# A change to a kernel

A Trainium2 kernel in raw Bass. Each change is traced through the code before it is run; then its result is given, and at the end why.

## The inputs

From the reference program:

~~~python
D_MODEL = 1024
BATCH = 1
SEQ = 128
DEPTH = 2
DEC_BATCH = 1
DEC_SEQ = 256
PAST_LEN = 128
GRID_W = 64
EPS = 1e-6
ROPE_BASE = 10000.0
N_EVEN = (DEPTH + 1) // 2
N_ODD = DEPTH // 2
DA_HEADS = 4
DA_DIM = 64
DA_WIDTH = DA_HEADS * 2 * DA_DIM
Q_BLOCK = 128
GLA_HEADS = 4
GLA_DK = 64
GLA_DV = 128
GLA_WIDTH = GLA_HEADS * GLA_DV
GLA_GATE_RANK = 16
GLA_TAU = 16.0
GLA_CHUNK = 64
MIX_WIDTH = DA_WIDTH + GLA_WIDTH
IN0_WIDTHS = (2 * DA_HEADS * DA_DIM, 2 * DA_HEADS * DA_DIM, DA_HEADS * 2 * DA_DIM,
              GLA_HEADS * GLA_DK, GLA_HEADS * GLA_DK, GLA_HEADS * GLA_DV, GLA_HEADS * GLA_DV,
              2 * GLA_GATE_RANK)
IN0_WIDTH = sum(IN0_WIDTHS)
S5_GROUP_CH = 16
S5_GROUPS = D_MODEL // S5_GROUP_CH
S5_P = 64
PEER_HEADS = 8
PEER_NKEYS = 128
PEER_N = PEER_NKEYS * PEER_NKEYS
PEER_QDIM = 256
PEER_TOPK = 16
PEER_TOKEN_BLOCK = 128
kernel_name = "hybrid_diffusion_prefix_step"
F32 = jnp.float32
~~~

The reference program's inputs, by name, type and shape:

~~~text
x_prompt: float32 [1, 128, 1024]
x_sample: float32 [1, 256, 1024]
cache_da_k: float32 [1, 1, 128, 8, 64]
cache_da_v: float32 [1, 1, 128, 4, 128]
state_gla: float32 [1, 1, 2, 4, 64, 128]
state_s5: float32 [1, 1, 2, 64, 64, 2]
c: float32 [1, 1024]
c_ctx: float32 [1024]
ada_w: float32 [2, 1024, 6144]
ada_b: float32 [2, 6144]
norm_g: float32 [2, 2, 1024]
final_norm_g: float32 [1024]
mix0_w_in: float32 [1, 1024, 3104]
mix0_w_out: float32 [1, 1024, 1024]
da_lam: float32 [1, 4, 64]
da_subln_g: float32 [1, 128]
gla_gate_up: float32 [1, 2, 16, 256]
gla_gate_bias: float32 [1, 2, 256]
gla_norm_g: float32 [1, 128]
s5_w_in: float32 [1, 1024, 1024]
s5_a_re: float32 [1, 2, 64, 64]
s5_a_im: float32 [1, 2, 64, 64]
s5_log_dt: float32 [1, 2, 64]
s5_b_re: float32 [1, 2, 64, 64, 16]
s5_b_im: float32 [1, 2, 64, 64, 16]
s5_c_re: float32 [1, 2, 64, 16, 64]
s5_c_im: float32 [1, 2, 64, 16, 64]
s5_d: float32 [1, 1024]
s5_w_out: float32 [1, 1024, 2048]
peer_w_query: float32 [2, 1024, 2048]
peer_sub_keys: float32 [2, 8, 2, 128, 128]
peer_u: float32 [2, 16384, 1024]
peer_v: float32 [2, 16384, 1024]
~~~

## The kernel

This version passes the check below. Parts that the changes do not touch are left out, as marked.

~~~python
import math
from contextlib import ExitStack
import numpy as np
import concourse.bass as bass
from concourse import mybir
from concourse.alu_op_type import AluOpType as ALU
ACT = mybir.ActivationFunctionType
F32 = mybir.dt.float32
F32R = mybir.dt.float32r
F16 = mybir.dt.float16
I32 = mybir.dt.int32
U32 = mybir.dt.uint32
X_AXIS = mybir.AxisListType.X
P = 128
D = 1024
KC = D // P
T = 384
TP = 128
NT = T // P
# ... lines 20 to 23 left out
NCH = T // CHUNK
PH = 8
TOPK = 16
NKEYS = 128
# ... lines 28 to 30 left out
EARLY_MODS = 2 * KC
# ... lines 32 to 40 left out
def constants():
# ... lines 42 to 61 left out
    row = (pos // 64).astype(np.float32)[:, None] * inv
# ... lines 63 to 67 left out
class Stage:
    def __init__(self, nc, sems, name):
        self.nc, self.sems, self.name, self.mem = nc, sems, name, ExitStack()
# ... lines 71 to 74 left out
    def sb(self, name, shape, dt=F32):
        return self.mem.enter_context(self.nc.sbuf_tensor(f"{self.name}_{name}", shape, dt))
    def ps(self, name, shape):
        return self.mem.enter_context(self.nc.psum_tensor(f"{self.name}_{name}", shape, F32))
    def sem(self, name):
        return self.sems.new(f"{self.name}_{name}")
class Semaphores:
    def __init__(self, nc):
        self.nc, self.taken = nc, []
# ... lines 84 to 90 left out
class Steps:
    def __init__(self, eng, sem, base=0):
        self.eng, self.sem, self.base, self.n = eng, sem, base, 0
# ... lines 94 to 105 left out
def modulation(nc, sems, cx, d, sp5, y, first):
    NW = 3
    N = EARLY_MODS // 4
    with Stage(nc, sems, "mod") as s:
        w = s.sb("w", [P, NW, KC, 512])
        bias, cond, sg, row = s.sb("bias", [P, EARLY_MODS]), s.sb("cond", [P, KC, 2]), s.sb("sg", [P, KC, 2]), s.sb("row", [P, NW, 512])
# ... lines 112 to 115 left out
        small, loaded = s.sem("small"), [s.sem(f"w{i}_loaded") for i in range(NW)]
        sig, silu, final = s.sem("sigmoid"), s.sem("silu"), s.sem("final_g_loaded")
        xloaded, squared, added, meant, rooted = (s.sem(x) for x in ("x_loaded", "squared", "squares_added", "meant", "rooted"))
        summed, copied, turned, stored = s.sem("summed"), s.sem("copied"), s.sem("turned"), s.sem("stored")
        own, cleared = s.sem("dve"), s.sem("rows_cleared")
        with nc.Block() as block:
            @block.sync
            def _(sp):
                sp.dma_start(cond[:], d["cond"]).then_inc(small, 16)
                sp.dma_start(sp5.raw[:], d["s5_par"]).then_inc(sp5.loaded, 16)
                sp.dma_start(sp5.h0[:], d["state_s5"]).then_inc(sp5.loaded, 16)
                sp.dma_start(cx.const[:], d["consts"][:, 0:C_KEEP]).then_inc(small, 16)
                sp.dma_start(bias[:], d["ada_b"][:, 0, 0:EARLY_MODS]).then_inc(small, 16)
                sp.dma_start(normg[:], d["norm_g"][:, 0]).then_inc(small, 16)
# ... lines 130 to 141 left out
            def _(pe):
                def turn(i):
                    pe.wait_ge(copied, i + 1)
                    if i >= NW:
                        pe.wait_ge(stored, i - NW + 1)
# ... lines 147 to 164 left out
            def _(act):
                act.wait_ge(cleared, 1)
                act.wait_ge(small, 64)
                nc.scalar.activation(sg[:], cond[:], ACT.Sigmoid).then_inc(sig, 1)
                sp5.curves(act)
                for i in range(N):
# ... lines 171 to 173 left out
                    nc.scalar.activation(row[0:2, i % NW], acc[0:2, i % NW, :], ACT.Copy).then_inc(copied, 1)
# ... lines 175 to 184 left out
            def _(dve):
                st = Steps(dve, own)
                nc.vector.memset(row[:], 0.0).then_inc(cleared, 1)
                st.done(nc.vector.memset(cx.ones[:], 1.0))
                st.done(nc.vector.memset(cx.eps[:], EPS))
                dve.wait_ge(small, 64)
# ... lines 191 to 195 left out
                def columns(i):
                    dve.wait_ge(turned, i + 1)
                    nc.vector.tensor_tensor(cx.modT[:, 4 * i:4 * i + 4, :],
                                            tr[:, i % NW].rearrange("p (b c) -> p b c", b=4)[:, :, 0:2],
                                            bias[:, 4 * i:4 * i + 4].unsqueeze(2).to_broadcast([P, 4, 2]), ALU.add).then_inc(stored, 1)
# ... lines 201 to 226 left out
                dve.wait_ge(stored, N)
# ... lines 228 to 230 left out
class First:
    N, SPLIT = 3, 2
    def __init__(self, nc, s, raw, tiles):
        self.nc, self.raw, self.tiles = nc, raw, tiles
        self.hi, self.lo = s.sb("hi", [P, self.SPLIT, KC, P]), s.sb("lo", [P, self.SPLIT, KC, P])
        self.loaded, self.high, self.split = [s.sem(f"w{i}_loaded") for i in range(self.N)], s.sem("high"), s.sem("split")
    def load(self, sp, i):
        sp.dma_start(self.raw[i], self.tiles[i]).then_inc(self.loaded[i], 16)
# ... lines 239 to 244 left out
class S5Tables:
    KEPT = KC * 5 * 8 * 8 + KC * 8 + 4 * 64
    ROT = 2 * 64 * 32
    def __init__(self, s, rotations):
        n = self.KEPT + (self.ROT if rotations else 0)
        self.all = s.sb("tab", [P, n])[:]
        self.at = 0
        self.wt = self.take(KC * 3 * QP * CH, "p (q r g s) -> p q r g s", q=KC, r=3, g=QP)
        self.vt = self.take(KC * 2 * QP * CH, "p (q r g s) -> p q r g s", q=KC, r=2, g=QP)
        self.mag8 = self.take(KC * QP, "p (q g) -> p q g", q=KC)
        self.z0 = self.take(2 * NPD, "p (r n) -> p r n", r=2)
        self.last = self.take(2 * NPD, "p (r n) -> p r n", r=2)
        self.stored = s.sem("tab_stored")
        if rotations:
            self.E = self.take(self.ROT, "p (r n m) -> p r n m", r=2, n=NPD)
# ... lines 260 to 263 left out
class S5Chain:
    TWO_PI_HI, TWO_PI_LO = 6.28125, 2 * math.pi - 6.28125
    ROUND = 1.5 * 2.0 ** 23
    def __init__(self, nc, s, tab):
        self.nc, self.tab = nc, tab
        self.raw, self.h0 = s.sb("raw", [P, 3, NPD]), s.sb("h0", [P, 2, NPD])
        self.dt, self.th, self.kk, self.r, self.s2, self.sn = (s.sb(n, [P, NPD]) for n in ("dt", "th", "kk", "r", "s2", "sn"))
        self.lr, self.li, self.den, self.t1, self.t2, self.mag, self.magc, self.inv = (
            s.sb(n, [P, NPD]) for n in ("lr", "li", "den", "t1", "t2", "mag", "magc", "inv"))
        self.rot, self.coef, self.r8 = s.sb("rot", [P, 2, NPD]), s.sb("coef", [P, 2, NPD]), s.sb("r8", [P, 2, 2, NPD])
        self.LP = s.sb("LP", [P, 2, NPD, 2 * MID + 2])
        self.ta, self.tb = s.sb("ta", [P, NPD * CS // 2]), s.sb("tb", [P, NPD * CS // 2])
        self.loaded, self.curved, self.asked, self.made = (s.sem(f"s5_{x}") for x in ("loaded", "curves", "asked", "made"))
        self.own, self.n, self.cur = s.sem("s5_dve"), 0, 0
# ... lines 278 to 280 left out
    def curves(self, act):
# ... lines 282 to 288 left out
        nc.scalar.activation(self.tab.mag8.rearrange("p q d -> p (q d)"), self.t2[:], ACT.Exp, scale=float(CH)).then_inc(self.curved, 1)
# ... lines 290 to 309 left out
    def small(self):
# ... lines 311 to 361 left out
    def rotations(self, dve, m, end):
        E, r8 = self.tab.E, self.r8
        both = lambda a: (a[:, 0], a[:, 1])
        while m < end:
# ... lines 366 to 369 left out
            part = tuple(a[:, 0:NPD * m].rearrange("p (n m) -> p n m", m=m) for a in (self.ta, self.tb))
# ... lines 371 to 400 left out
    def inner(self, dve, dr):
# ... lines 402 to 407 left out
        part = tuple(a[:, 0:NPD * CH // 2].rearrange("p (q j m) -> p q j m", q=KC, m=CH) for a in (self.ta, self.tb))
# ... lines 409 to 416 left out
def norm(nc, sems, cx, name, hi, lo, layer=0, which=0, m=None, gate=None, final=None):
    with Stage(nc, sems, name) as s:
        sq, root, rstd, h = s.sb("sq", [P, KC, T]), s.sb("root", [P, T]), s.sb("rstd", [P, T]), s.sb("h", [P, KC, T])
        ss = s.ps("ss", [P, T])
        ready, squared, summed, rooted, own, stored = (s.sem(x) for x in ("x_ready", "squared", "summed", "rooted", "dve", "stored"))
        with nc.Block() as block:
# ... lines 423 to 429 left out
            def _(act):
                for k in range(KC):
                    act.wait_ge(ready, k + 1)
# ... lines 433 to 436 left out
            def _(dve):
                st = Steps(dve, own)
                if m is None:
                    dve.sem_inc(ready, KC)
                else:
                    for k in range(KC):
# ... lines 443 to 447 left out
                        ins.then_inc(ready, 1)
# ... lines 449 to 451 left out
                dve.wait_ge(ready, KC)
                st.done(nc.vector.tensor_tensor(h[:], cx.x[:], rstd[:].unsqueeze(1).to_broadcast([P, KC, T]), ALU.mult))
                st.settle()
                for k in range(KC):
                    if final is not None:
                        nc.vector.tensor_scalar(h[:, k], h[:, k], cx.finalg[:, k:k + 1], None, ALU.mult).then_inc(stored, 1)
# ... lines 458 to 466 left out
            if final is not None:
                @block.sync
                def _(sp):
                    sp.wait_ge(stored, KC)
                    sp.dma_start(final, h[:]).then_inc(ready, 16)
                    sp.wait_ge(ready, KC + 16)
class Norm:
    def __init__(self, nc, s, cx, hi, lo, layer, which, sq, h, root, rstd):
        self.nc, self.cx, self.hi, self.lo, self.layer, self.which = nc, cx, hi, lo, layer, which
        self.sq, self.h, self.root, self.rstd = sq, h, root, rstd
        self.squared, self.summed, self.rooted, self.inverted = (s.sem(f"n_{x}") for x in ("squared", "summed", "rooted", "inverted"))
        self.scaled, self.shifted, self.high, self.ready = (s.sem(f"n_{x}") for x in ("scaled", "shifted", "high", "ready"))
# ... lines 479 to 503 left out
    def lows(self, dve):
        nc, cx = self.nc, self.cx
        for k in range(KC + 2):
# ... lines 507 to 511 left out
            if k >= 2:
                dve.wait_ge(self.high, k - 1)
                lo_part(nc, self.lo[:, k - 2], self.h[:, k - 2], self.hi[:, k - 2]).then_inc(self.ready, 1)
    def scales(self, dve):
# ... lines 516 to 519 left out
        for k in range(KC + 2):
            if k < KC:
                nc.vector.tensor_tensor(self.sq[:, k], cx.x[:, k], self.rstd, ALU.mult).then_inc(self.scaled, 1)
            if k >= 2:
                dve.wait_ge(self.high, k - 1)
                lo_part(nc, self.lo[:, k - 2], self.h[:, k - 2], self.hi[:, k - 2]).then_inc(self.ready, 1)
class Rows:
    AHEAD = 2
    def __init__(self, nc, s, cx, d, first, n, at, silu, ring, used):
        self.nc, self.cx, self.d, self.first, self.n, self.at = nc, cx, d, first, n, at
        self.silu, self.ring, self.spare = silu, ring, used
        self.filled, self.used = s.sem("silu_loaded"), s.sem("row_used")
        self.loaded = [s.sem(f"row{b}_loaded") for b in range(self.AHEAD)]
    def begin(self, sp, kept=True):
        sp.dma_start(self.silu, self.d["silu" if kept else "cond_rows"]).then_inc(self.filled, 16)
    def load(self, sp, i):
        if i >= self.AHEAD:
            sp.wait_ge(self.used, i - self.AHEAD + 1)
        sp.dma_start(self.ring[:, i % self.AHEAD], self.d["ada_rows"][self.first + i]).then_inc(self.loaded[i % self.AHEAD], 16)
# ... lines 539 to 549 left out
def mix_input(nc, sems, cx, d, w_dram, hi, lo, y, v, tab, chain, first):
    NW = 3
    NY, NV = 18, 8
    N, WITH = NY + NV, 2 * KC
    with Stage(nc, sems, "in0") as s:
# ... lines 555 to 560 left out
        with Stage(nc, sems, "row") as x:
            silu, ring, spare, vt = x.sb("silu", [P, 2, D]), x.sb("ring", [P, Rows.AHEAD, D]), x.sb("spare", [P, D]), x.sb("vt", [P, 2, T])
            x.sb("rest", [P, 2 * KC * T - 5 * D - 2 * T])
        loaded = [s.sem(f"w{i}_loaded") for i in range(NW)]
# ... lines 565 to 567 left out
        nm = Norm(nc, s, cx, hi, lo, 0, 0, y, h, None, None)
# ... lines 569 to 571 left out
        with nc.Block() as block:
            @block.sync
            def _(sp):
                for i in range(First.N, N):
# ... lines 576 to 578 left out
                    if i == NW + 2:
                        sp.wait_ge(nm.ready, KC)
# ... lines 581 to 586 left out
                    if i == 12:
                        sp.dma_start(cx.const0[:], d["consts"][:, C_KEEP:C_ALL]).then_inc(tables, 16)
                        sp.wait_ge(chain.made, 1)
                        sp.dma_start(d["s5_tab"], tab.all).then_inc(tab.stored, 16)
# ... lines 591 to 595 left out
                sp.wait_ge(tab.stored, 16)
                sp.wait_ge(tables, 16)
            @block.tensor
            def _(pe):
                def product(i):
                    u = i % NW
                    if i < First.SPLIT:
                        pe.wait_ge(first.split, i + 1)
# ... lines 604 to 608 left out
                    for k in range(KC):
                        if i == 0:
                            pe.wait_ge(nm.ready, k + 1)
# ... lines 612 to 628 left out
            def _(act):
                def high_part(i):
# ... lines 631 to 634 left out
                    else:
                        act.wait_ge(first.loaded[i], 16)
# ... lines 637 to 643 left out
                for i in range(N):
# ... lines 645 to 647 left out
                    else:
                        out = vt[:, (i - NY) % 2]
                        if i == NY:
                            act.wait_ge(nm.ready, KC)
# ... lines 652 to 692 left out
class Ahead:
    SIZE = 3 * 2 * KC * P + 2 * T
    RING = 3
    def __init__(self, nc, sems, layer):
        self.nc, self.layer = nc, layer
        with Stage(nc, sems, f"pq{layer}") as s:
            self.ur, self.uh, self.ul = (s.sb(x, [P, 2, KC, P]) for x in ("ur", "uh", "ul"))
            self.sum, self.last = s.sb("sum", [P, T]), s.sb("last", [P, T])
            self.loaded = [s.sem(f"q{b}_loaded") for b in range(2)]
            self.high, self.low, self.squared, self.added = (s.sem(f"q_{x}") for x in ("high", "low", "squared", "added"))
    def load(self, sp, d, b):
        src = d["w_query"][self.layer, b:b + 1]
        sp.dma_start(self.ur[:, b], src.rearrange("a p k m -> p (a k) m")).then_inc(self.loaded[b], 16)
# ... lines 706 to 722 left out
def mix_output(nc, sems, cx, d, hi, lo, first, ahead):
    NW, N = 4, KC
    with Stage(nc, sems, "out0") as s:
        s.sb("first", [P, 2 * First.SPLIT * KC * P])
# ... lines 727 to 732 left out
        loaded = [s.sem(f"w{i}_loaded") for i in range(NW)]
        high, split, summed, updated = (s.sem(x) for x in ("high", "split", "summed", "x_updated"))
        small, own = s.sem("small_loaded"), s.sem("dve")
# ... lines 736 to 738 left out
        with nc.Block() as block:
            @block.sync
            def _(sp):
                def load(i):
                    if i >= NW + First.N:
                        sp.wait_ge(split, i - NW - First.SPLIT + 1)
                    sp.dma_start(w[:, i % NW], d["w_out0"][i]).then_inc(loaded[i % NW], 16)
                load(First.N)
                rows.begin(sp)
                sp.dma_start(bias[:], d["ada_b"][:, 0, EARLY_MODS:EARLY_MODS + IN_ROWS + OUT_ROWS]).then_inc(small, 16)
                sp.dma_start(normg[:], d["norm_g"][:, 1]).then_inc(small, 16)
# ... lines 750 to 761 left out
            def _(dve):
# ... lines 763 to 779 left out
                dve.wait_ge(small, 32)
# ... lines 781 to 800 left out
            def _(pe):
                for i in range(N):
                    u = i % NW
                    if i < First.SPLIT:
                        pe.wait_ge(first.split, i + 1)
# ... lines 806 to 816 left out
            def _(act):
                def high_part(i):
                    u = i % NW
                    if i < First.N:
                        act.wait_ge(first.loaded[i], 16)
# ... lines 822 to 838 left out
def scan_output(nc, sems, cx, d, scanned, hi, lo, fin, ahead):
    NW, N = 4, 2 * KC
    with Stage(nc, sems, "out1") as s:
# ... lines 842 to 844 left out
        loaded = [s.sem(f"w{i}_loaded") for i in range(NW)]
        high, split, summed, updated = (s.sem(x) for x in ("high", "split", "summed", "x_updated"))
        gelud, ghigh, ready, sig, gated, kept = (s.sem(x) for x in ("gelu", "gelu_high", "inputs_ready", "sigmoid", "gated", "states_stored"))
        with nc.Block() as block:
# ... lines 849 to 860 left out
            def _(dve):
# ... lines 862 to 875 left out
                for k in range(KC):
# ... lines 877 to 879 left out
                    lo_part(nc, lo[:, k], g[:, k], hi[:, k]).then_inc(ready, 1)
# ... lines 881 to 894 left out
            def _(pe):
                for i in range(N):
# ... lines 897 to 904 left out
                    for k in range(KC):
                        if i == 0:
                            pe.wait_ge(ready, k + 1)
# ... lines 908 to 960 left out
def attention(nc, sems, cx, d, y, v, o, cache):
# ... lines 962 to 965 left out
    with Stage(nc, sems, "att") as s:
# ... lines 967 to 969 left out
        mx, nm, den, rd, rl = (s.sb(n, [P, 2, 2]) for n in ("mx", "nm", "den", "rd", "rl"))
# ... lines 971 to 973 left out
        loaded, out = cache.attention, s.sem("k_v_stored")
# ... lines 975 to 978 left out
        with nc.Block() as block:
# ... lines 980 to 1032 left out
            def _(dve):
# ... lines 1034 to 1043 left out
                def maxima(i):
# ... lines 1045 to 1049 left out
                    nc.vector.tensor_scalar(nm[:, i % 2], mx[:, i % 2], -SC, None, ALU.mult).then_inc(maxed, 1)
# ... lines 1051 to 1095 left out
class Caches:
    def __init__(self, s):
        self.ck, self.cv = s.sb("ck", [P, HEADS, P]), s.sb("cv", [P, 512])
        self.lp = s.sb("lp", [P, 4, 64])
        self.gu, self.gb, self.s0 = s.sb("gu", [16, 2, 256]), s.sb("gb", [P, 4]), s.sb("s0", [P, 4, P])
        self.ga, self.gg = s.sb("ga", [P, 1]), s.sb("gg", [P, 1])
        self.attention, self.gla = s.sem("att_loaded"), s.sem("gla_loaded")
    def load(self, sp, d):
        sp.dma_start(self.lp[:], d["da_lam"]).then_inc(self.attention, 16)
        sp.dma_start(self.ck[:], d["cache_k"]).then_inc(self.attention, 16)
        sp.dma_start(self.cv[:], d["cache_v"]).then_inc(self.attention, 16)
        sp.dma_start(self.gu[:], d["gate_up"]).then_inc(self.gla, 16)
        sp.dma_start(self.gb[:], d["gate_bias"]).then_inc(self.gla, 16)
        sp.dma_start(self.s0[:], d["state_gla"]).then_inc(self.gla, 16)
        sp.dma_start(self.ga[:], d["subln_g"]).then_inc(self.gla, 16)
        sp.dma_start(self.gg[:], d["gla_g"]).then_inc(self.gla, 16)
def gla(nc, sems, cx, d, y, v, oa, o, hi, lo, cache, first):
    QG, KG, LOW_ = 8, 10, 16
    X = 4
    FA, FG = 1.0 - (0.8 - 0.6 * math.exp(-0.3 * 0)), 1.0
    r = y[:, 12:16]
    with Stage(nc, sems, "gla") as s:
# ... lines 1118 to 1135 left out
        scored, masked, outed, ocopied, stored = (s.sem(x) for x in ("scored", "masked", "o_done", "o_copied", "stored"))
# ... lines 1137 to 1143 left out
        with nc.Block() as block:
            @block.sync
            def _(sp):
# ... lines 1147 to 1149 left out
                sp.dma_start(d["new_gla"], sf[:]).then_inc(stored, 16)
                sp.wait_ge(stored, 16)
# ... lines 1152 to 1243 left out
            def _(dve):
# ... lines 1245 to 1276 left out
                bc = b[:].rearrange("p x (c i) -> p x c i", c=NCH)
# ... lines 1278 to 1366 left out
            def _(act):
# ... lines 1368 to 1400 left out
                for k in range(HEADS):
                    high_part(k, oa[:, k])
                    if k == 1:
                        act.wait_ge(keyed, 1)
                        for i in range(First.SPLIT):
                            first.high_part(act, i)
# ... lines 1407 to 1416 left out
TH = NT * PH
NB = NKEYS
CT = 8
HALF = P // 2
LOW = 10
# ... lines 1422 to 1430 stand in the diff
class Plan:
    def __init__(self, fetched, groups, held, each, values, whole, deal):
        self.fetched = self.first = fetched
        self.folded = fetched == HALF
        self.tokens = T - fetched
        self.tiles = range(fetched // P, NT)
        self.chunks, self.parts = self.tokens // CT, self.tokens // HALF
        self.held, self.each, self.values = held, each, values
        self.stored = self.parts - held
        self.odd_stored = (self.parts + 1) // 2 - held
        self.spans = [range(sum(groups[:g]), sum(groups[:g + 1])) for g in range(len(groups))]
        assert self.spans[-1].stop == self.chunks
        self.last = GATED + len(groups)
        self.ring = self.last + TAIL
        self.whole_from = NB - self.ring if whole else NB
        self.fetches = [[] for _ in range(self.last + NB)]
        first = 0
        for a, b, n in deal:
            for i in range(n):
                self.fetches[self.last + a + i * (b - a) // n].append(first + i)
            first += n
# ... lines 1452 to 1458 stand in the diff
        self.plan, self.n = plan, n
    def place(self, ahead=0):
        return (self.n + ahead) % self.plan.ring
    def has(self, ahead):
        return self.n + ahead < NB
    def whole(self, ahead=0):
        return self.n + ahead >= self.plan.whole_from
# ... lines 1466 to 1500 stand in the diff
        v, (u, o) = self.nc.vector, divmod(i, self.OPS)
        q, kind, dr = u // 4, u // 2 % 2, u % 2
        b, n = q % 2, QP * CH
        half = slice(dr * QUAD, (dr + 1) * QUAD)
        shape = [P, QUAD, CH, GC]
        steps = lambda a: a.rearrange("p g (s c) -> p g s c", c=GC)
        chans = lambda k: self.bc[:, b, 2 * kind + k, half].unsqueeze(2).to_broadcast(shape)
        tables = lambda k: self.tab[:, b, (3 * kind + k) * n:(3 * kind + k + 1) * n].rearrange("p (g s) -> p g s", g=QP)[:, half].unsqueeze(3).to_broadcast(shape)
        re, im, part = steps(self.out[:, u % 2, 0]), steps(self.out[:, u % 2, 1]), steps(self.part[:])
        if o == 0:
            if u % 4 == 0:
                dve.wait_ge(self.loaded[b], 48 * (q // 2 + 1))
            if u >= 2:
                dve.wait_ge(self.stored, 16 * (u - 1))
            ins = v.tensor_tensor(re, chans(0), tables(0), ALU.mult)
        if o == 1:
            if u:
                dve.wait_ge(self.built, self.OPS * u)
            ins = v.tensor_tensor(part, chans(1), tables(1 if kind else 2), ALU.mult)
        if o == 2:
            dve.wait_ge(self.built, self.OPS * u + 2)
            ins = v.tensor_tensor(re, re, part, ALU.add)
        if o == 3:
            ins = v.tensor_tensor(im, chans(0), tables(1), ALU.mult)
        if o == 4:
            dve.wait_ge(self.built, self.OPS * u + 3)
            ins = v.tensor_tensor(part, chans(1), tables(0), ALU.mult)
        if o == 5:
            dve.wait_ge(self.built, self.OPS * u + 5)
            ins = v.tensor_tensor(im, im, part, ALU.subtract if kind else ALU.add)
        ins.then_inc(self.built, 1)
def peer(nc, sems, cx, d, layer, ahead):
    plan = PLANS[layer]
    with Stage(nc, sems, f"peer{layer}") as s:
# ... lines 1535 to 1537 left out
        s.sb("rest", [P, 2 * KC * T - D])
# ... lines 1539 to 1543 left out
class Fetch:
    def __init__(self, s, plan, layer):
        self.RING = RING_ROWS[layer]
        self.layer, self.n = layer, 2 * plan.fetched
        self.h, self.rows, odd = s.sb("fh", [P, D]), s.sb("frow", [P, self.RING, D]), s.sb("fsum", [P, D])
        self.sums = self.h[:], odd[:]
        self.index = s.sb("fidx", [P, P], U32)
        self.gate, self.act, self.weight = (s.sb(x, [P, P]) for x in ("fgate", "fact", "fw"))
        self.turned, self.copied, self.indexed, self.gated, self.moved, self.shared = (
            s.sem(f"f_{x}") for x in ("h_turned", "h_copied", "indexed", "gates", "index_moved", "gates_moved"))
        self.loaded = [s.sem(f"f_row{b}_loaded") for b in range(self.RING)]
        self.used, self.curved = s.sem("f_used"), s.sem("f_gelu")
def mix_experts(nc, s, cx, d, layer, plan, hi, lo, acc, total, ahead):
# ... lines 1557 to 1559 left out
    FROM, TOKENS, EACH, VALUES = plan.first, plan.tokens, plan.each, plan.values
    held = plan.stored * HALF
# ... lines 1562 to 1564 left out
    nm = Norm(nc, s, cx, hi, lo, layer, 1, piece[:, 0:KC], piece[:, KC:2 * KC], piece[:, 2 * KC], piece[:, 2 * KC + 1])
# ... lines 1566 to 1569 left out
    with Stage(nc, s.sems, f"ret{layer}") as x:
# ... lines 1571 to 1576 left out
        posd, bd, row = x.sb("posd", [P, T, 2], F16), x.sb("bd", [P, T, 2], F16), x.sb("row", [P, T], F16)
# ... lines 1578 to 1583 left out
        stg = x.sb("stg", [P, 2, NKEYS, HALF])
        o1, oh, ol = (x.sb(k, [P, 2, CT, P], F16) for k in ("o1", "oh", "ol"))
    with Stage(nc, s.sems, f"val{layer}") as x:
        vr, vh, vl = (x.sb(k, [P, 2, D]) for k in ("vr", "vh", "vl"))
        gr = x.sb("gr", [P, 2, plan.stored, EACH * HALF])
# ... lines 1589 to 1595 stand in the diff
        pair = x.sb("w", [P, 2, 2 * TOKENS])
        spare_vr = x.sb("more_vr", [P, VALUES - 2, D]) if VALUES > 2 else None
    edge = HALF if plan.folded else 0
    def loaded_value(n):
        return vr[:, n % VALUES] if n % VALUES < 2 else spare_vr[:, n % VALUES - 2]
    wh, wl = pair[:, :, edge:edge + TOKENS], pair[:, :, TOKENS:2 * TOKENS]
    bank = s.ps("s", [P, 2, 512])
    if layer == 0:
        silu_loaded, late_loaded, row_used = s.sem("silu_loaded"), s.sem("late_loaded"), s.sem("row_used")
        row_loaded = [s.sem(f"row{b}_loaded") for b in range(ROWS_AHEAD)]
# ... lines 1606 to 1615 left out
        s.sem(x) for x in ("gates_applied", "v_high", "v_low", "w_high", "w_low", "valued"))
    gates_dram = d["gates"]
    with nc.Block() as block:
        @block.sync
        def _(sp):
# ... lines 1621 to 1626 left out
            def gate(m):
                src = gates_dram[0:plan.stored, :, m * EACH:(m + 1) * EACH, :]
# ... lines 1629 to 1637 left out
            sp.wait_ge(nm.ready, KC)
# ... lines 1639 to 1660 left out
            def slot(z):
# ... lines 1662 to 1668 left out
                if z.has(2):
                    if (z.n + 1) % EACH == 0 and z.n + 1 + EACH < NB:
# ... lines 1671 to 1674 left out
                if layer == 0:
                    if z.n == ROWS_FROM - ROWS_AHEAD:
# ... lines 1677 to 1680 left out
                    for row in (r for r in range(LATE_MODS) if row_slot(r) - ROWS_AHEAD == z.n):
                        if row >= ROWS_AHEAD:
                            sp.wait_ge(row_used, row - ROWS_AHEAD + 1)
                        sp.dma_start(mrow[:, row % ROWS_AHEAD], d["ada_rows"][IN_ROWS + OUT_ROWS + row]).then_inc(row_loaded[row % ROWS_AHEAD], 16)
                    builds.transfers(sp, z.n)
            for n in range(NB):
# ... lines 1687 to 1693 stand in the diff
                pe.wait_ge(drained, m + 1)
                a = 0 if m < J else FROM
                o = bank[:, b, 0:T - a]
                for k in range(KC):
# ... lines 1698 to 1703 left out
                    if first:
                        pe.wait_ge(nm.ready, k + 1)
# ... lines 1706 to 1733 left out
            mm.then_inc(nm.summed, 1)
            pe.wait_ge(keys_loaded, 16)
            for j in range(J):
# ... lines 1737 to 1739 left out
                if j == 1 and plan.fetched:
                    pe.wait_ge(nm.shifted, KC)
# ... lines 1742 to 1803 left out
        def _(act):
            copy = ACT.Copy
            def high(m, b, turn, sem=uhigh):
                act.wait_ge(uload[b], turn * 16 + 16)
                act.wait_ge(scored, m + 1)
                if sem is uhigh:
# ... lines 1810 to 1828 left out
            def gates(c):
                part, at = c * CT // HALF, c * CT % HALF
                half = plan.half(part)
                if at == 0 and part >= 2:
                    if half == 0:
                        act.wait_ge(gst0, part // 2 * 16 * PIECES)
                    else:
                        act.wait_ge(gst1, part // 2 * 16)
                        act.wait_ge(gst2, part // 2 * 16 * (PIECES - 1))
# ... lines 1838 to 1844 left out
            def store_piece(c, part, k):
# ... lines 1846 to 1848 left out
                if half == 0 and k < PIECES:
                    act.dma_start(gates_dram[part][:, keys], stg[:, 0, keys]).then_inc(gst0, 16)
                elif half == 1 and k == 0:
                    act.dma_start(gates_dram[part][:, keys], stg[:, 1, keys]).then_inc(gst1, 16)
                elif half == 1 and k < PIECES:
                    act.dma_start(gates_dram[part][:, keys], stg[:, 1, keys]).then_inc(gst2, 16)
            def store_rest(part, a, b):
                act.dma_start(gates_dram[part][:, a:b], stg[:, 1, a:b]).then_inc(gst2, 16)
# ... lines 1857 to 1954 left out
        def _(dve):
            st = Steps(dve, own)
            v = nc.vector
            def best(j, half):
                x = sc if half == 0 else sc2
                for t in range(NT):
                    row = x[:, j, t] if half == 0 else x[:, j % 2, t]
                    ins = st.done(v.max(v16[:, t * PH + j // 2, j % 2, 8 * half:8 * half + 8], row))
                return st.n
            def find(j, half):
                for t in range(NT):
                    row = sc[:, j, t] if half == 0 else sc2[:, j % 2, t]
# ... lines 1967 to 1974 left out
            for j in range(J):
                dve.wait_ge(kcopied, j + 1)
                first = best(j, 0)
# ... lines 1978 to 1980 left out
                dve.wait_ge(own, first)
# ... lines 1982 to 2025 left out
            def at_least(x, a):
                row = table(a).rearrange("p (a b) -> p a b", b=2).unsqueeze(1).to_broadcast(pairs)
# ... lines 2028 to 2090 left out
            def fetched(i):
                b, k = i % ft.RING, i % plan.fetched
                row = ft.rows[:, b]
                dve.wait_ge(ft.loaded[b], 16 * (i // ft.RING + 1))
                if i < plan.fetched:
                    v.scalar_tensor_tensor(row, row, 1.0, ft.h[:], ALU.mult, ALU.mult, accum_out=ft.act[:, k:k + 1]).then_inc(ft.used, 1)
# ... lines 2097 to 2107 left out
                if k < 2:
                    v.tensor_scalar(out, row, w, None, ALU.mult).then_inc(ft.used, 1)
                else:
                    dve.wait_ge(ft.used, i - 1)
                    v.scalar_tensor_tensor(out, row, w, out, ALU.mult, ALU.add).then_inc(ft.used, 1)
# ... lines 2113 to 2161 left out
            v.memset(acc[:, 2 * plan.tiles[0]:], 0.0)
# ... lines 2163 to 2169 left out
            def modulate(row, cs):
                dve.wait_ge(row_loaded[row % ROWS_AHEAD], row // ROWS_AHEAD * 16 + 16)
                if row:
                    dve.wait_ge(row_used, row)
                else:
                    dve.wait_ge(silu_loaded, 16)
                for c in cs:
                    out = mrow[:, row % ROWS_AHEAD] if c else spare[:]
                    ins = v.scalar_tensor_tensor(out, mrow[:, row % ROWS_AHEAD], 1.0, silu[:, c], ALU.mult, ALU.mult,
                                                 accum_out=cx.modT[:, 2 * MODS - LATE_MODS + row, c:c + 1])
                if c:
                    ins.then_inc(row_used, 1)
# ... lines 2182 to 2189 left out
                st.settle()
                for h in range(2):
                    st.done(v.tensor_tensor(cx.scale[:, 1, h], one[:, h], normg[:, h].unsqueeze(2).to_broadcast([P, KC, 2]), ALU.mult))
            def slot(z):
                if z.has(1):
# ... lines 2195 to 2201 stand in the diff
                    if layer == 0:
                        builds.operations(dve, z.n)
                    if not z.whole(1):
                        value_low(z, 1)
# ... lines 2206 to 2208 left out
            for n in range(NB):
# ... lines 2210 to 2212 left out
            if plan.fetched:
                dve.wait_ge(ft.used, ft.n)
                dve.wait_ge(scored, J + NB + 2)
                st.done(v.tensor_tensor(total[:], ft.sums[0], ft.sums[1], ALU.add))
                st.settle()
def add_experts(nc, sems, cx, name, layer, plan, acc, total):
    dense = 2 * plan.tiles[0]
# ... lines 2220 to 2255 left out
CH = 8
GC = P // CH
MID = 4
NPAIR = 32
NPD = 2 * NPAIR
QUAD = 4
QP = 2 * QUAD
CP, CS = TP // CH, (T - TP) // CH
# ... lines 2264 to 2267 left out
def s5_input(nc, sems, cx, d, u, y, par):
    NW = 2
    with Stage(nc, sems, "in1") as s:
# ... lines 2271 to 2274 left out
        uq, U = s.sb("uq", [P, 2, CH, CP + CS]), s.sb("U", [CP + CS, 2, QP, CH, GC])
        acc, ss = s.ps("acc", [P, NW, 512]), s.ps("ss", [P, T])
        pa, pb = s.ps("pa", [P, 2, 512]), s.ps("pb", [P, 2, 512])
        loaded = [s.sem(f"w{i}_loaded") for i in range(NW)]
        masked, split, summed, copied = (s.sem(x) for x in ("masked", "split", "summed", "copied"))
# ... lines 2280 to 2285 stand in the diff
            return (slice(at, at + m), slice(0, m), 1) if dr == 0 else (slice(at + n + 1 - m, at + n + 1), slice(0, m), -1)
        def pre_parts(dr, at, n):
            return (slice(at + 1, at + n + 1), slice(0, n), 1) if dr == 0 else (slice(at, at + n), slice(0, n), -1)
        with nc.Block() as block:
            @block.sync
            def _(sp):
                for i in range(NW):
                    sp.dma_start(w[:, i], d["s5_w_in"][i]).then_inc(loaded[i], 16)
                sp.dma_start(E[:].rearrange("p r n m -> p (r n m)"), d["s5_tab"][:, S5Tables.KEPT:]).then_inc(tabled, 16)
# ... lines 2295 to 2304 stand in the diff
                    pe.wait_ge(split, i + 1)
                    if i >= NW:
                        pe.wait_ge(copied, i - NW + 1)
                    o = acc[:, i % NW, 0:T]
                    for k in range(KC):
                        if i == 0:
                            pe.wait_ge(nm.ready, k + 1)
# ... lines 2312 to 2315 left out
                def turn(q):
# ... lines 2317 to 2319 left out
                    for st_ in range(CH):
                        mm = pe.matmul(pa[0:CP + CS, st_ // 4, (st_ % 4) * P:(st_ % 4 + 1) * P], uq[:, q % 2, st_], cx.ident, start=True, stop=True)
                    mm.then_inc(ut, 1)
                def chunk(q):
# ... lines 2324 to 2326 left out
                    for g in range(QP):
# ... lines 2328 to 2330 left out
                nm.sums(pe, ss[:])
# ... lines 2332 to 2339 left out
            def _(act):
                def group(q):
# ... lines 2342 to 2344 left out
                    for h_ in range(2):
                        src = pa[0:CP + CS, h_, :].rearrange("k (s g c) -> k s g c", s=CH // 2, g=QP)
                        ins = nc.scalar.activation(U[:, q % 2, :, h_ * CH // 2:(h_ + 1) * CH // 2, :].rearrange("k g s c -> k s g c"), src, ACT.Copy)
# ... lines 2348 to 2354 left out
                nm.squares(act)
                nm.shifts(act, ss[:])
                for i in range(KC + 2):
# ... lines 2358 to 2362 left out
                    if i < KC:
# ... lines 2364 to 2366 left out
                        nc.scalar.activation(uq[:, i % 2], u[:, i].rearrange("p (k s) -> p s k", s=CH), ACT.Copy).then_inc(uqc, 1)
# ... lines 2368 to 2370 left out
            def _(dve):
# ... lines 2372 to 2379 left out
                def before(dr):
                    for at, n in SEQS:
                        to, fr, way = pre_parts(dr, at, n)
                        for ri in range(2):
                            m8 = par.mag8[:, :, dr * QUAD:(dr + 1) * QUAD].unsqueeze(3).to_broadcast([P, KC, QUAD, n])
# ... lines 2385 to 2390 left out
                for i in range(NW):
                    parts(i)
                for c in (0, CP + 1, SLOTS):
                    v.memset(par.uc[:, :, c:c + 1], 0.0)
                for dr, a, b, c in ((0, 0, CP + 1, SLOTS - 1), (1, CP, SLOTS - 1, CP + 1)):
# ... lines 2396 to 2414 stand in the diff
    NQ, NSTATES = KC, 14
    with Stage(nc, sems, "s5") as s:
        W, V = s.sb("W", [P, 2, 2, QP, P]), s.sb("V", [P, 2, 2, QP, P])
        wa = s.sb("wa", [P, QP, P])
        WT = s.sb("WT", [P, 2, QP, P])
        MS = s.sb("MS", [P, QP, P])
        uq, ma = s.sb("uq", [P, 2, QP, SLOTS + 1]), s.sb("ma", [P, 2, 2, QUAD, SLOTS])
        W2 = QUAD * SLOTS
# ... lines 2423 to 2425 left out
        Y, SF = s.sb("Y", [ROWS, CH, QP, GC]), s.sb("SF", [P, 2, NPD])
        tp, big, X, yp = (s.ps(n, [P, 2, 512]) for n in ("tp", "big", "X", "yp"))
# ... lines 2428 to 2433 left out
        def rot(tab, n, k):
            return tab[:, bass.ds(n, 1), k].rearrange("p a (d j) n -> p (a d) (j n)", d=2)
# ... lines 2436 to 2441 left out
        with nc.Block() as block:
            @block.sync
            def _(sp):
                def load(n, b, kind, to, sem):
                    for dr in range(2):
                        src = d["s5_wv"][bass.ds(n * 4 + (2 * kind + dr), 1)]
                        sp.dma_start(to[:, b, :, dr * QUAD:(dr + 1) * QUAD, :].rearrange("p r g m -> p r (g m)"),
                                     src.rearrange("a p r g m -> p (a r) (g m)")).then_inc(sem[b], 16)
                for b in range(2):
                    load(b, b, 0, W, wload)
                    load(b, b, 1, V, vload)
                with sp.Fori(1, NQ // 2) as i:
                    for b in range(2):
                        sp.wait_ge(product, i * 4 + (2 * b - 2))
                        load(i * 2 + b, b, 0, W, wload)
# ... lines 2457 to 2543 left out
            def _(act):
                def inputs(n, b):
                    nc.scalar.activation(uq[:, b], par.uc[:, bass.ds(n * QP, QP), :], ACT.Copy).then_inc(uqd, 1)
# ... lines 2547 to 2555 left out
                def turn_copies(n):
                    for rnd in range(4):
                        act.wait_ge(turned, n * 4 + rnd + 1)
                        ri, dr = rnd // 2, rnd % 2
                        nc.scalar.activation(WT[:, ri, dr * QUAD:(dr + 1) * QUAD, :].rearrange("p j m -> p (j m)"), tp[:, rnd % 2, :], ACT.Copy).then_inc(wtc, 1)
# ... lines 2561 to 2651 left out
class S5Parameters:
    def __init__(self, s):
        self.dskip, self.masks = s.sb("dskip", [P, KC]), s.sb("masks", [P, 2, P])
        self.tab = S5Tables(s, rotations=False)
        self.wt, self.vt, self.mag8, self.z0, self.last = self.tab.wt, self.tab.vt, self.tab.mag8, self.tab.z0, self.tab.last
        self.pre, self.post = s.sb("pre", [P, KC, 2, QP, SLOTS]), s.sb("post", [P, KC, 2, QP, SLOTS])
        self.uc = s.sb("uc", [P, 2 * NPAIR, SLOTS + 1])
def build(nc, d):
# ... lines 2660 to 2664 left out
    with Stage(nc, sems, "g") as g:
# ... lines 2666 to 2671 left out
        with Stage(nc, sems, "l0") as s:
# ... lines 2673 to 2676 left out
            with Stage(nc, sems, "s5t") as s2, Stage(nc, sems, "fw") as s3:
                tab = S5Tables(s2, rotations=True)
                chain, first = S5Chain(nc, s2, tab), First(nc, s3, [v[:, i].rearrange("p h (k c) -> p (h k) c", c=P) for i in range(NT)], d["w_in0"])
                modulation(nc, sems, cx, d, chain, y, first)
                mix_input(nc, sems, cx, d, d["w_in0"], hi, lo, y, v, tab, chain, first)
            with Stage(nc, sems, "o0") as s2:
# ... lines 2683 to 2685 left out
                with Stage(nc, sems, "fo") as s3:
                    raw = y[:, 0:KC].rearrange("p k t -> p (k t)").rearrange("p (i k c) -> p i k c", i=First.N, c=P)
                    first = First(nc, s3, [raw[:, i] for i in range(First.N)], d["w_out0"])
                gla(nc, sems, cx, d, y, v, oa, og, hi, lo, cache, first)
                mix_output(nc, sems, cx, d, hi, lo, first, ahead)
# ... lines 2691 to 2715 left out
def layouts(i):
# ... lines 2717 to 2746 left out
    bc = [i["s5_b_re"][0], i["s5_b_im"][0], i["s5_c_re"][0].transpose(0, 1, 3, 2), i["s5_c_im"][0].transpose(0, 1, 3, 2)]
    bc = np.stack([by_pair(a).reshape(P, KC, QP, GC) for a in bc], 2)
    d["s5_bc"] = np.ascontiguousarray(bc.transpose(1, 0, 2, 3, 4))
    step = np.arange(P) // GC
# ... lines 2751 to 2760 left out
def kernel(**inputs):
    import concourse.bacc as bacc
    from concourse.bass_utils import run_bass_kernel_spmd
    nc = bacc.Bacc("TRN2", target_bir_lowering=False, num_devices=1)
    arrays = layouts({k: np.asarray(v) for k, v in inputs.items()})
    d = {k: nc.dram_tensor(f"in_{k}", a.shape, F32, kind="ExternalInput").ap() for k, a in arrays.items()}
# ... lines 2767 to 2773 stand in the diff
    r = run_bass_kernel_spmd(nc, [{f"in_{k}": a for k, a in arrays.items()}], core_ids=[0]).results[0]
    y = r["out_y"].transpose(2, 1, 0).reshape(T, D)
    s5 = r["out_new_s5"].reshape(2, 64, 2, KC, 2, QUAD)
    return (
# ... lines 2778 to 2783 left out
~~~

## The check

Each version is built for the chip and then run in the instruction-level simulator with its race detector on. The run must end, and the outputs must be finite and agree with the reference within bounds. A version can fail by a data race, a semaphore race, a deadlock, NaN or inf, wrong values, a read of memory that it has not written, or a refusal by the build. The simulator fills memory that was never written with NaN and refuses most reads of bytes that still belong to an earlier tile.

## Change 1, to the kernel above

~~~diff
--- before.py
+++ after.py
@@ -1422,9 +1422,10 @@
 FIRST, HOLD, TAIL = 16, 2, 4
 GATED = FIRST + HOLD
 ROWS_AHEAD = 2
-ROWS_FROM = 6
+ROWS_FROM, ROWS_WHOLE = 6, 78
 def row_slot(row):
-    return ROWS_FROM + 2 * row
+    halves = (ROWS_WHOLE - ROWS_FROM) // 2
+    return ROWS_FROM + 2 * row if row < halves else ROWS_WHOLE + row - halves
 SOON = 32
 REST = (NKEYS - SOON) // 2
 PIECES = NKEYS // SOON
@@ -1452,7 +1453,7 @@
         assert first == 2 * fetched
     def half(self, part):
         return (part + self.parts) % 2
-PLANS = (Plan(64, [3] * 12 + [2] * 2, 0, 1, 2, False, ((0, 8, 20), (8, 92, 92), (92, NB, 16))),
+PLANS = (Plan(64, [3] * 12 + [2] * 2, 0, 1, 2, False, ((0, 8, 16), (8, 92, 88), (92, NB, 24))),
          Plan(128, [2] * 16, 1, 4, 4, True, ((0, NB, 256),)))
 class Slot:
     def __init__(self, plan, n):
@@ -1466,35 +1467,44 @@
     def turn(self, ahead):
         return (self.n + ahead) // 2
 class Builds:
-    UNITS, OPS = 4 * KC, 6
+    OPS, IN_SLOTS = 6, 6
     FROM, EACH = ROWS_FROM + 2, 2
     SIZE = 2 * 4 * 8 * 16 + 2 * 5 * 8 * 8 + 2 * 2 * 4 * P + 4 * P
-    def __init__(self, nc, s, d):
-        self.nc, self.d = nc, d
-        self.bc = s.sb("bc", [P, 2, 4, QP, GC])
-        self.tab = s.sb("tab", [P, 2, 5 * QP * CH])
-        self.out, self.part = s.sb("out", [P, 2, 2, QUAD, P]), s.sb("part", [P, QUAD, P])
+    def __init__(self, nc, s, d, first, tiles, memory=None):
+        self.nc, self.d, self.first, self.tiles, self.units = nc, d, first, tiles, 4 * tiles
+        if memory is None:
+            self.bc = s.sb("bc", [P, 2, 4, QP, GC])
+            self.tab = s.sb("tab", [P, 2, 5 * QP * CH])
+            self.out, self.part = s.sb("out", [P, 2, 2, QUAD, P]), s.sb("part", [P, QUAD, P])
+        else:
+            big, small = (a.rearrange("p k t -> p (k t)") for a in memory)
+            self.out = big[:, 0:4 * QUAD * P].rearrange("p (b r g c) -> p b r g c", b=2, r=2, g=QUAD)
+            self.bc = big[:, 4 * QUAD * P:4 * QUAD * P + 8 * QP * GC].rearrange("p (b x g c) -> p b x g c", b=2, x=4, g=QP)
+            self.tab = small[:, 0:10 * QP * CH].rearrange("p (b n) -> p b n", b=2)
+            self.part = small[:, 10 * QP * CH:10 * QP * CH + QUAD * P].rearrange("p (g c) -> p g c", g=QUAD)
         self.loaded = [s.sem(f"bc{b}_loaded") for b in range(2)]
         self.built, self.stored = s.sem("builds"), s.sem("builds_stored")
     def slot_of(self, op):
         return self.FROM + op // self.EACH
     def load(self, sp, q):
-        b, n = q % 2, QP * CH
+        b, n, g = q % 2, QP * CH, self.first + q
         if q >= 2:
             sp.wait_ge(self.built, 4 * self.OPS * (q - 1))
-        sp.dma_start(self.bc[:, b], self.d["s5_bc"][q]).then_inc(self.loaded[b], 16)
-        sp.dma_start(self.tab[:, b, 0:3 * n], self.d["s5_tab"][:, q * 3 * n:(q + 1) * 3 * n]).then_inc(self.loaded[b], 16)
-        sp.dma_start(self.tab[:, b, 3 * n:5 * n], self.d["s5_tab"][:, 3 * KC * n + q * 2 * n:3 * KC * n + (q + 1) * 2 * n]).then_inc(self.loaded[b], 16)
+        sp.dma_start(self.bc[:, b], self.d["s5_bc"][self.first + q]).then_inc(self.loaded[b], 16)
+        sp.dma_start(self.tab[:, b, 0:3 * n], self.d["s5_tab"][:, g * 3 * n:(g + 1) * 3 * n]).then_inc(self.loaded[b], 16)
+        sp.dma_start(self.tab[:, b, 3 * n:5 * n], self.d["s5_tab"][:, 3 * KC * n + g * 2 * n:3 * KC * n + (g + 1) * 2 * n]).then_inc(self.loaded[b], 16)
     def transfers(self, sp, n):
-        for q in range(KC):
+        for q in range(self.tiles):
             if n == (ROWS_FROM - 2 if q < 2 else self.slot_of(4 * self.OPS * (q - 1) - 1) + 1):
                 self.load(sp, q)
-        for u in range(self.UNITS):
+        for u in range(self.units):
             if n == self.slot_of(self.OPS * (u + 1) - 1) + 1:
-                sp.wait_ge(self.built, self.OPS * (u + 1))
-                sp.dma_start(self.d["s5_wv"][u], self.out[:, u % 2]).then_inc(self.stored, 16)
+                self.store(sp, u)
+    def store(self, sp, u):
+        sp.wait_ge(self.built, self.OPS * (u + 1))
+        sp.dma_start(self.d["s5_wv"][4 * self.first + u], self.out[:, u % 2]).then_inc(self.stored, 16)
     def operations(self, dve, n):
-        for i in range(self.UNITS * self.OPS):
+        for i in range(self.units * self.OPS):
             if self.slot_of(i) == n:
                 self.operation(dve, i)
     def operation(self, dve, i):
@@ -1589,7 +1599,7 @@
         if layer == 0:
             silu, mrow, spare = x.sb("silu", [P, 2, D]), x.sb("mrow", [P, ROWS_AHEAD, D]), x.sb("spare", [P, D])
             bias, normg, one = x.sb("bias", [P, LATE_MODS]), x.sb("normg", [P, 2, KC]), x.sb("one", [P, 2, KC, 2])
-            builds = Builds(nc, x, d)
+            builds = Builds(nc, x, d, 0, Builds.IN_SLOTS)
             x.sb("kept", [P, 2 * NKEYS * HALF - 6 * D - 2 * TOKENS - (3 + ROWS_AHEAD) * D - LATE_MODS - 6 * KC - Builds.SIZE])
         else:
             x.sb("kept", [P, 2 * NKEYS * HALF - 6 * D - 2 * plan.stored * EACH * HALF])
@@ -1687,7 +1697,7 @@
                 slot(Slot(plan, n))
             sp.wait_ge(xback, 16)
             if layer == 0:
-                sp.wait_ge(builds.stored, 16 * Builds.UNITS)
+                sp.wait_ge(builds.stored, 16 * builds.units)
         @block.tensor
         def _(pe):
             def product(m, b, low, base, whole=False, first=False):
@@ -2195,7 +2205,10 @@
                     apply(z, 1)
                     if layer == 0:
                         for row in range(LATE_MODS):
-                            if row_slot(row) in (z.n, z.n - 1):
+                            if row_slot(row) >= ROWS_WHOLE:
+                                if row_slot(row) == z.n:
+                                    modulate(row, (0, 1))
+                            elif row_slot(row) in (z.n, z.n - 1):
                                 modulate(row, (z.n - row_slot(row),))
                         if z.n == row_slot(LATE_MODS - 1) + 2:
                             modulated()
@@ -2280,6 +2293,8 @@
         tabled, kept = s.sem("rotations_loaded"), s.sem("kept_loaded")
         uqc, ut, uu, ub, ucd = (s.sem(n) for n in ("u_ordered", "u_turned", "u_grouped", "u_chunked", "uc_copied"))
         nm = Norm(nc, s, cx, hi, lo, 1, 0, y, h, root[:], rstd[:])
+        rest = Builds(nc, s, d, Builds.IN_SLOTS, KC - Builds.IN_SLOTS, (y, h[:]))
+        BESIDE = 5
         quads = lambda a: a.rearrange("p (q d j) n -> p q d j n", d=2, j=QUAD)
         def post_parts(dr, at, n):
             m = min(n + 1, CS)
@@ -2295,10 +2310,21 @@
                 sp.dma_start(par.tab.all, d["s5_tab"][:, 0:S5Tables.KEPT]).then_inc(kept, 16)
                 sp.dma_start(par.dskip[:], d["s5_d"]).then_inc(kept, 16)
                 sp.dma_start(par.masks[:], d["s5_masks"]).then_inc(kept, 16)
+                stored = 0
                 for i in range(NW, KC):
                     sp.wait_ge(split, i - NW + 1)
                     sp.dma_start(w[:, i % NW], d["s5_w_in"][i]).then_inc(loaded[i % NW], 16)
+                    if i == NW:
+                        sp.wait_ge(nm.ready, KC)
+                        for q in range(rest.tiles):
+                            rest.load(sp, q)
+                    while rest.OPS * (stored + 1) <= BESIDE * (i - 2 * NW + 1):
+                        rest.store(sp, stored)
+                        stored += 1
+                for u in range(stored, rest.units):
+                    rest.store(sp, u)
                 sp.wait_ge(kept, 48)
+                sp.wait_ge(rest.stored, 16 * rest.units)
             @block.tensor
             def _(pe):
                 def product(i):
@@ -2396,19 +2422,29 @@
                     for e in (a, b):
                         v.memset(quads4(par.pre[:].rearrange("p q r g n -> p (q r) g n"), dr)[:, :, :, e:e + 1], 0.0)
                     v.memset(quads4(par.post[:].rearrange("p q r g n -> p (q r) g n"), dr)[:, :, :, c:c + 1], 0.0)
+                def beside(i):
+                    for o in range(BESIDE * (i - NW), BESIDE * (i - NW + 1)):
+                        rest.operation(dve, o)
                 nm.scales(dve)
                 parts(2)
+                beside(2)
                 dve.wait_ge(tabled, 16)
                 dve.wait_ge(kept, 48)
                 parts(3)
                 before(0)
+                beside(3)
                 parts(4)
                 before(1)
+                beside(4)
                 parts(5)
                 behind(0)
+                beside(5)
                 parts(6)
                 behind(1)
+                beside(6)
                 parts(7)
+                for o in range(BESIDE * (KC - NW - 1), rest.units * rest.OPS):
+                    rest.operation(dve, o)
 def quads4(a, dr):
     return a[:, :, dr * QUAD:(dr + 1) * QUAD, :]
 def s5_scan(nc, sems, cx, d, u, par, y, fin):
@@ -2767,7 +2803,7 @@
     d.update({k: nc.dram_tensor(f"out_{k}", s, F32, kind="ExternalOutput").ap() for k, s in OUTS.items()})
     d["s5_tab"] = nc.dram_tensor("s5_tab", (P, S5Tables.KEPT + S5Tables.ROT), F32).ap()
     d["silu"] = nc.dram_tensor("silu", (P, 2, D), F32).ap()
-    d["s5_wv"] = nc.dram_tensor("s5_wv", (Builds.UNITS, P, 2, QUAD, P), F32).ap()
+    d["s5_wv"] = nc.dram_tensor("s5_wv", (4 * KC, P, 2, QUAD, P), F32).ap()
     d["x_kept"] = nc.dram_tensor("x_kept", (P, KC, T), F32).ap()
     d["gates"] = nc.dram_tensor("gates", (2 * NT, P, NKEYS, P // 2), F32).ap()
     build(nc, d)
~~~

### Trace

1. Hunks in order.
- `row_slot` becomes two-rate, with `ROWS_WHOLE` 78.
- `PLANS[0]` gets a new deal.
- `Builds` takes `first`, `tiles` and optional `memory`, and `store` is split out.
- Layer 0 builds 6 tiles, and its tail waits on `builds.units`.
- DVE's `slot` calls `modulate(row, (0, 1))` for late rows.
- `s5_input` gets `rest`, 2 tiles living in `y` and `h`, with four new semaphores.
- SP there gains loads and stores. DVE gains `beside` and a tail.
- DRAM `s5_wv` is sized `4 * KC`, still 32.

2. Row slots. `halves` = (78-6)//2 = 36. Row 0 goes to slot 6, row 35 to 76 and 77, row 36 to 78, row 37 to 79. At n = 78, `row_slot(row) >= ROWS_WHOLE` takes row 36 alone, and row 35 matches only 76 and 77. No row is done twice or skipped. The value of `LATE_MODS` is not printed, but the new slots never lie later than the old ones, so the last row still falls inside the loop.

3. Can the tighter row loads deadlock? SP loads row r at `row_slot(r) - 2` and waits `row_used` >= r-1. For r = 36 that is slot 76, needing row 34 (finished in slot 75). For r = 37 it is slot 77, needing row 35's second half in DVE slot 77. For r = 38 it is slot 78, needing row 36 in DVE slot 78. So SP in slot n now waits on DVE in slot n. DVE's modulate there needs a row loaded in slot n-2, and `builds.operations` comes after it. The `z.has(2)` fetches stand before the row load on SP and serve n+2. Row r-2 is finished before its buffer is overwritten. The printed lines form no cycle; some waits of `apply` are left out.

4. Back-to-back halves in one `modulate`. c = 0 reads `mrow` into `spare`, then c = 1 reads `mrow` and writes it in place. That is a write after a read on one engine, nothing between. Does c = 1 read anything c = 0 wrote? Its inputs are `mrow` and `silu[:, 1]`, and its accumulator goes to column 1, so there is no read after write. The Trainium skill's vector engine page states that the stale case is a read after a write, and that ScalarE and VectorE queues are strict FIFO. Both instructions walk the same elements at the same pace, so c = 1 likely does not overtake c = 0's read. `Builds.operation` does guard such a reuse of `part`, so a stricter detector remains a doubt. The rewrite of `spare` by the next row is behind `dve.wait_ge(row_used, row)`. `modulated()` still runs two slots after the last row.

5. Deal. 16+88+24 = 128 = 2*64, which meets the assert. The largest index is 32 + 92 + 23*36//24 = 158, and the list has 32+128 = 160 entries. Fetch 64 moves from slot 48 to slot 8 + 48*84//88 = 53, later, which gives its producers more time.

6. Layer 0 builds. 24 units are 144 operations, slots 8 to 79; the last store is in slot 80. Tiles 0 to 5 load at slot 4 (q < 2) and at 8+12(q-1), so q = 5 loads at 56 for use at 68. Stores write `s5_wv` 0 to 23, and the final wait is 16*24, matching. The SBUF allocation is unchanged.

7. Shapes of `rest`. `big` uses 4*4*128 = 2048 for `out`, then 8*8*16 = 1024 for `bc`, total 3072 = 8*384, exactly KC*T. `small` uses 640 + 512 = 1152 of 3072. `bc[:, b]` is [P,4,8,16], as `s5_bc[q]`. `out[:, u % 2]` is [P,2,4,128], as a row of `s5_wv`. Table columns use g = 6, 7, and tile 7 ends at 3*8*64 and 5*8*64, within `KEPT`. How `y` is sliced is left out; `Norm` already uses it as its KC-by-T `sq`.

8. Are `y` and `h` free? SP waits `nm.ready` >= 8 before `rest.load`. Each `ready` comes from `lo_part`, which reads `h` after `dve.wait_ge(self.high, k - 1)`. ACT reads `sq` to make `h` before `high`, and PE's sums precede `rstd`. So every norm access is finished at 8. DVE's first operation waits `loaded[0]` >= 48, hence is after that too, and `part` is written later still. Any other user of `h` or `y` in the block would be in left-out lines; `u` and `y` are separate arguments of the scan.

9. Does SP's wait at i = 2 block the norm? w0 and w1 were issued before, and parts(0), parts(1) precede `nm.scales`. The w2 load precedes the wait, and parts(2) comes after `scales`. No cycle.

10. Store schedule by hand, 5*(i-3): i = 2, 3, 4 give -5, 0, 5, so none. i = 5 gives 10 and stores unit 0, needing built 6; beside(3) runs operations 5 to 9 after parts(3), and parts(4) uses w4, already issued. i = 6 gives 15 and stores unit 1, needing 12, reached in beside(4). i = 7 gives 20 and stores unit 2, needing 18, reached in beside(5). In each trip the w load comes first.

11. The reverse direction. Operation 12 in beside(4) needs stored 16: store 0, issued after split 4 and built 6, both earlier. Operation 18 in beside(5) needs store 1, after split 5. Operation 24 in beside(6) needs store 2, after split 6, and `loaded[1]` 48. Operation 30 needs store 3, in SP's tail loop. beside covers 0 to 24 and the tail 25 to 47, which is 48. No gap or hang.

12. Shared store semaphore. Unit u waits 16*(u-1) while store u-1 may be in flight, and DMA completions are not FIFO by the Trainium skill's DMA page, so partial increments of store u-1 could help meet it on silicon. Is that newly introduced? `builds.stored` has the same structure: DVE's wait follows the issue of operation 6u-1 and SP's issue of store u-1 follows built 6u, with no order between them. The new stage makes it no looser in ordering, though operations now run closer together in the tail. It stays the main semaphore doubt.

13. Within a unit the waits on `built` cover each read after write: op 2 waits 6u+2, op 5 waits 6u+5. `rest.built` starts from zero in its own semaphore. Stores 24 to 31 of `s5_wv` end before the block does, through `rest.stored` 128. The semaphore budget is not printed.

14. Weighing. No certain fault was found. The riskiest new access is the DMA and DVE reuse of `y` and `h`, closed by `sp.wait_ge(nm.ready, KC)` and the `loaded` wait behind it. Next come the store semaphore and the adjacent modulate halves. The forecast is a pass.

Verdict before the run: it passes the check (chance of passing: 79 in 100).

### Result

The version failed with a semaphore race.

~~~text
SemaphoreRace: SP (I-16528) increments semaphore 131:in1_builds_stored from 16 to 32 and is not ordered after DVE (I-17170)'s wait for it >= 16, which can be met by SP (I-16524) (incremented it to 16) and also by this update: on hardware the wait may pass after either.
~~~

## Trying a fix

Step 12 holds the fault: `in1_builds_stored` is `rest.stored`, I-17170 is DVE's wait at operation 12 (u = 2), I-16524 is store 0 and I-16528 store 1. Store 1 must follow store 0's completion; waiting in the shared `store` also covers layer 0 without another semaphore.

~~~diff
--- before.py
+++ after.py
@@ -1502,4 +1502,6 @@
                 self.store(sp, u)
     def store(self, sp, u):
+        if u:
+            sp.wait_ge(self.stored, 16 * u)
         sp.wait_ge(self.built, self.OPS * (u + 1))
         sp.dma_start(self.d["s5_wv"][4 * self.first + u], self.out[:, u % 2]).then_inc(self.stored, 16)
~~~

Store u is now issued only after all 16*u increments before it, so its increments follow those counted by DVE's wait for 16*(u-1). No semaphore or memory is added. The new wait needs only a DMA already issued on SP, so it closes no cycle with DVE, and the final counts of 128 and 384 stand. What remains is a second fault hidden in the reuse of `y` and `h` or in left-out lines. Chance of passing: 88 in 100.

The patched version passed the check.

The run confirms the cure in the simulator; the patched version was not run on a chip. It gives up the overlap of two stores. With one semaphore for both buffers and operation 12's wait left at 16, that order is needed, since a store that follows operation 12's wait also follows store 0's completion. A semaphore for each buffer would remove the fault too and would let two stores overlap: the next store to the same buffer is issued only after the operations behind the wait. No run shows that layer 0 needed the added wait; it was not tested alone.

## Why change 1 failed

An increment that a wait for at least a count did not include is safe when it is ordered after the wait, or after the increments that the wait did count. The old `store` gave neither: operation 11 brings `built` to 12, which releases store 1 just before the wait of operation 12. The Trainium skill's DMA page gives the mechanism: partial increments of two DMAs in flight can fill one count together. A chip could be harmed (not run): unit 2 could overwrite `out[:, 0]` while store 0 still reads it.

Before the change only layer 0 ran these lines, paced by `builds.transfers(sp, z.n)`. Slot numbers alone do not order the pair, since store 1 and operation 12 both fall in slot 14; what kept that use from being reported likely lies in left-out waits.

The trace in hindsight. Step 12 found the place and closed it wrongly. It noted that store u-1 may be in flight, that its increments "could help meet" the wait, and that there is "no order between them", then set this aside because `builds.stored` "has the same structure". The pacing differs in the printed code: layer 0 stores inside slots, while `s5_input` stores from its own loop, where SP waits only for `split`, `built` and, once, `nm.ready`. None of these, as waited for before store 1, follows the wait of operation 12. "The new stage makes it no looser in ordering" had no support.

Step 11 walked the same pair but asked only about deadlock. It did not ask whether store 1, released in the same `beside(4)`, could raise the semaphore before the wait passed. The final totals of steps 6 and 13 hold, yet they say nothing about the intermediate waits.

Step 4 names the wrong page for one fact: the strict FIFO queues of ScalarE and VectorE are stated on the PSUM and TensorE pages. This did not affect the verdict.

To carry over. When a double-buffered DMA store is moved to another loop, take each intermediate wait on its semaphore and check that every store that the wait does not count is issued after that wait, or after the completion of the stores that the wait counts. If it is neither, a semaphore shared by both buffers cannot tell which store has finished.
